# A change to a kernel

A Trainium2 kernel in Tile. Each change is traced through the code before it is run; then its result is given, and at the end why.

## The inputs

From the reference program:

~~~python
D_MODEL = 1024
BATCH = 1
SEQ = 256
DEPTH = 2
GRID_W = 64
CTX_LEN = 256
HEAD_DIM = 64
N_MIXERS = 4
GROUP_W = D_MODEL // N_MIXERS
HEADS = GROUP_W // HEAD_DIM
KV_HEADS_A = HEADS // 2
KV_HEADS_D = HEADS // 2
DIFF_DIM = HEAD_DIM // 2
WINDOW = 128
BLOCK_Q = 128
NA_ROWS = 8
NA_COLS = 16
ROPE_BASE = 10000.0
N_EXPERTS = 16
N_EXPERT_GROUPS = 4
EXPERTS_PER_GROUP = N_EXPERTS // N_EXPERT_GROUPS
TOP_K = 2
D_EXPERT = D_MODEL // 2
MOE_BLOCK = 256
ADA_CHUNKS = 6
EPS = 1e-6
NEG = -1e30
F32 = jnp.float32
COL_SIZES = (HEADS * HEAD_DIM, KV_HEADS_A * HEAD_DIM, KV_HEADS_A * HEAD_DIM,
             HEADS * HEAD_DIM, HEADS * HEAD_DIM, HEADS * HEAD_DIM,
             HEADS * 2 * DIFF_DIM, HEADS * 2 * DIFF_DIM, HEADS * HEAD_DIM,
             HEADS * HEAD_DIM, KV_HEADS_D * HEAD_DIM, KV_HEADS_D * HEAD_DIM)
D_IN = sum(COL_SIZES)
kernel_name = "hybrid_headgroup_diffusion_moe_trunk"
_drawn_inputs = setup_inputs
def setup_inputs(seed: int = 0) -> dict:
    key = jax.random.key(seed)
    ks = jax.random.split(key, 23)
    D = D_MODEL
    def nrm(k, shape, s):
        return jax.random.normal(k, shape, jnp.float32) * s
    def gain(k, shape):
        return 1.0 + 0.02 * jax.random.normal(k, shape, jnp.float32)
    return {
        "x": nrm(ks[0], (BATCH, SEQ, D), 1.0),
        "c": nrm(ks[1], (BATCH, D), 1.0),
        "ctx": nrm(ks[2], (BATCH, CTX_LEN, D), 1.0),
        "c_ctx": nrm(ks[3], (D,), 1.0),
        "ada_w": nrm(ks[4], (DEPTH, D, ADA_CHUNKS * D), 0.25 * D ** -0.5),
        "ada_b": nrm(ks[5], (DEPTH, ADA_CHUNKS * D), 0.02),
        "norm_mix_g": gain(ks[6], (DEPTH, D)),
        "norm_ffn_g": gain(ks[7], (DEPTH, D)),
        "w_in": nrm(ks[8], (DEPTH, D, D_IN), D ** -0.5),
        "qk_g_win": gain(ks[9], (DEPTH, 2, HEAD_DIM)),
        "qk_g_na": gain(ks[10], (DEPTH, 2, HEAD_DIM)),
        "qk_g_diff": gain(ks[11], (DEPTH, 2, DIFF_DIM)),
        "qk_g_gqa": gain(ks[12], (DEPTH, 2, HEAD_DIM)),
        "sink_win": nrm(ks[13], (DEPTH, HEADS), 0.5),
        "rpb_na": nrm(ks[14], (DEPTH, HEADS, 2 * NA_ROWS - 1, 2 * NA_COLS - 1), 0.1),
        "lambda_diff": nrm(ks[15], (DEPTH, 4, DIFF_DIM), 0.1),
        "out_gain": gain(ks[16], (DEPTH, D)),
        "w_out": nrm(ks[17], (DEPTH, D, D), D ** -0.5),
        "router_w": nrm(ks[18], (D, N_EXPERTS), D ** -0.5),
        "router_b": nrm(ks[19], (N_EXPERTS,), 0.01),
        "w_gate": nrm(ks[20], (DEPTH, N_EXPERTS, D, D_EXPERT), D ** -0.5),
        "w_up": nrm(ks[21], (DEPTH, N_EXPERTS, D, D_EXPERT), D ** -0.5),
        "w_down": nrm(ks[22], (DEPTH, N_EXPERTS, D_EXPERT, D), D_EXPERT ** -0.5),
    }
def setup_inputs(seed=0):
    import zlib
    import numpy as np
    out = dict(_drawn_inputs(seed))
    spreads = {}
    factors = {'norm_mix_g': 5.553,
     'norm_ffn_g': 3.436,
     'qk_g_win': 8.0,
     'qk_g_na': 8.0,
     'qk_g_diff': 8.0,
     'qk_g_gqa': 8.0,
     'sink_win': 8.0,
     'rpb_na': 6.792,
     'lambda_diff': 4.655,
     'out_gain': 8.0}
    for name, (base, spread) in spreads.items():
        noise = np.random.default_rng([zlib.crc32(name.encode()), seed]).standard_normal(out[name].shape)
        drawn = base * np.exp(spread * noise) if base else spread * noise
        out[name] = __import__('jax').numpy.asarray(drawn.astype(out[name].dtype))
    for name, factor in factors.items():
        out[name] = (out[name] * factor).astype(out[name].dtype)
    return out
~~~

## The kernel

This version passes the check below. Parts that the changes do not touch are left out, as marked.

~~~python
import math
from contextlib import ExitStack, nullcontext
import numpy as np
import concourse.bass as bass
import concourse.tile as tile
from concourse import mybir
from concourse.ap import dram_disjoint_views
from concourse.masks import make_identity
F32 = mybir.dt.float32
F32R = mybir.dt.float32r
F16 = mybir.dt.float16
BF16 = mybir.dt.bfloat16
I32 = mybir.dt.int32
AF = mybir.ActivationFunctionType
OP = mybir.AluOpType
AX = mybir.AxisListType
D = 1024
L = 2
# ... lines 19 to 21 left out
NE = 16
# ... lines 23 to 27 left out
NC = (0, 5)
ND = 1
NB = ((4, 5, 7, 3, 6, 8, 2, 1, 0), (1, 3, 4, 0, 5, 2, 6, 7, 8))
PK = dict(c=(0, 16), nmg=(16, 16), og=(32, 16), rw=(48, 128), nfg=(176, 16), ab=(192, 16))
PKN = 208
RW = dict(g=(0, 2 * 448), sink=(896, 8), rb=(904, 16), lam=(920, 256))
RWN = 1176
CN = dict(rope=(0, 2 * 192), bm=(384, 64))
# ... lines 36 to 42 stand in the diff
    nc = tc.nc
    ctx = ExitStack()
    V, S, G, PE = nc.vector, nc.scalar, nc.gpsimd, nc.tensor
    def pool(name, bufs=1, space=None, stack=None, side=None):
        kw = {} if space is None else dict(space=space)
        if side is not None:
# ... lines 49 to 56 left out
    def psum(tag):
        return ps.tile([128, 512], F32, name=tag, bufs=dict(mm=2, ada=1, tr=2, S=2, o=1)[tag])
    def pinned(ins):
        tc.keep_in_program_order(ins)
    def prefer(l, *by):
        return tc.high_priority(by[l])
    rots = dict()
    def psum_x(tag, l, n):
        if l == 0:
            return psum(tag)
        rots[tag] = rots.get(tag, 0) + 1
        return psum("ada" if rots[tag] % n == 0 else tag)
    jobs = []
# ... lines 70 to 76 stand in the diff
        rings[tag] = pl
        for i in range(len(order)):
            pl.tile([128, 2048], F32, name=f"w{tag}{i}", bufs=1)
        slots_free.extend((tag, i) for i in order)
        pump()
    def add_tile(tag, t):
        fixed[tag, 0] = t
        slots_free.append((tag, 0))
        pump()
    def slot(x):
        return fixed[x] if x in fixed else rings[x[0]].tile([128, 2048], F32, name=f"w{x[0]}{x[1]}", bufs=1)
    def drop_ring(tag):
        assert all(x[0] != tag for x in used)
        slots_free[:] = [x for x in slots_free if x[0] != tag]
    def stream(out, in_):
        with tc.issue_after(state["dma"]) if state["dma"] is not None else nullcontext():
            state["dma"] = nc.sync.dma_start(out, in_).ins
# ... lines 94 to 100 stand in the diff
            slots_free.remove(x)
            t = slot(x)
            tv = t.rearrange("p (k n) -> p k n", n=view)
            stream(tv, src.rearrange("(k p) n -> p k n", p=128))
            issued.append((nm, x, tv))
            state["emit"] += 1
# ... lines 107 to 114 stand in the diff
        for _ in range(n):
            slots_free.append(used.pop(0))
        pump()
    ada_q = []
    def jobs_ada(n):
        for _ in range(n):
            l, cg, k = ada_q.pop(0)
            jobs.append((f"ada{l}{cg}", 2048, a["ada_w"][l, 128 * k:128 * k + 128, 2048 * cg:2048 * cg + 2048]))
    for l in range(L):
# ... lines 124 to 127 left out
    order = [nm for g in GROUPS for nm in CHUNKS[g]]
    def job_in(l, nm):
        jobs.append((f"in{l}{nm}", 256, a["w_in"][l, :, CH[nm]:CH[nm] + 256]))
    for l in range(L):
        if l == 0:
            job_in(0, order[0])
            for j in range(4):
                for h in range(2):
# ... lines 136 to 142 stand in the diff
        for g in GROUPS:
            c0 = 128 * YC[g]
            jobs.append((f"out{l}{g}", 1024, a["w_out"][l, c0:c0 + 256]))
        for e in range(NE + 1):
            for hk in range(2):
                for nm in ("w_gate", "w_up"):
                    if e < NE:
                        jobs.append((f"e{l}", 512, a[nm][l, e, 512 * hk:512 * hk + 512]))
# ... lines 151 to 156 stand in the diff
    rw, cn, tri = tab[:, 0:RWN], tab[:, RWN:RWN + CNN], tab[:, RWN + CNN:RWN + CNN + 256]
    def pkv(nm):
        o, n = PK[nm]
        return pk[:, o:o + n]
    def rwv(nm):
        o, n = RW[nm]
        return rw[:, o:o + n]
    scr2 = const.tile([128, 2, 8, 32], F32, name="sc")
    sc, rwp = scr2[:, 0], scr2[:, 1]
    V.memset(sc, 0.0)
    e1 = small.tile([128, 16], F32, name="c_e", bufs=1)
    S.activation(e1, pkv("c"), AF.Exp, scale=-1.0)
    V.tensor_scalar(e1, e1, 1.0, None, op0=OP.add)
    V.reciprocal(e1, e1)
    V.tensor_mul(sc[:, :, 0:2], pkv("c").rearrange("p (k s) -> p k s", s=2), e1.rearrange("p (k s) -> p k s", s=2))
    X = {}
    def load_X(p, src, ts, dma):
        xx = p.tile([128, len(ts), D], F32, name=f"x{ts[0]}")
        for i, t in enumerate(ts):
            X[t] = xx[:, i]
            dma(X[t], src[128 * t:128 * t + 128])
# ... lines 178 to 194 left out
    def late_consts():
# ... lines 196 to 211 left out
        V.tensor_scalar(C["tri"][:, 0], iot, pcol, -NEG, op0=OP.is_gt, op1=OP.mult)
        V.tensor_scalar(C["tri"][:, 1], iot, pcol, -NEG, op0=OP.is_lt, op1=OP.mult)
# ... lines 214 to 217 left out
        for nm, n, b in (("rep64", 64, 0), ("rep32", 32, 64)):
# ... lines 219 to 226 left out
        for t in range(4):
            V.tensor_scalar(C["tid"][:, t, 0:1], pcol, 128.0 * t - 1024.0, None, op0=OP.add)
            V.tensor_scalar(C["tid"][:, t, 1:2], C["tid"][:, t, 0:1], 2.0, None, op0=OP.mult)
# ... lines 230 to 238 left out
        V.tensor_copy(C["rwp"][:, :, 0:16], pkv("rw").rearrange("p (k e) -> p k e", e=16))
        return C
    def rsqrt(out, x, d, c=1.0):
        V.tensor_scalar(x, x, 1.0 / (d * c * c), EPS / (c * c), op0=OP.mult, op1=OP.add)
        state["pow"] = G.tensor_tensor(out, x, mhalf[:x.shape[0], :x.shape[1]], op=OP.pow).ins
# ... lines 244 to 250 stand in the diff
            ab = acur["b"] = scr.tile([128, 512], F32, name="abr")
            G.memset(ab, 0.0)
            for s in range(2):
                nc.scalar.dma_start(ab[s:128:32], a["ada_b"][l, 2048 * cg:2048 * cg + 2048].rearrange("(c n) -> c n", c=4))
# ... lines 255 to 262 stand in the diff
        V.tensor_add(ab, pa, ab)
        if cg:
            for s in range(2):
                r0 = ((l * 2 + cg - 1) * 2 + s) * 4
                nc.scalar.dma_start(amd[r0:r0 + 4], ab[s:128:32])
        pt = psum("tr").rearrange("p (q n) -> p q n", n=128)
        for q in range(4):
            PE.transpose(pt[:, q], ab[:, 128 * q:128 * q + 128], ident)
        c0, c1, d0 = ((0, 4, 0), (2, 4, 16), (0, 2, 24))[cg]
        for s in range(2):
            V.tensor_copy(modT[l][:, s, d0:d0 + 4 * (c1 - c0)].rearrange("p (c q) -> p c q", q=4),
                          pt[:, :, 32 * c0 + s:32 * c1:32].rearrange("p q c -> p c q"))
    def ada_block(j, scr):
        pa = psum(("ada", "o")[j % 2])
        with tc.high_priority(200):
            for h in range(2):
                w = next_w(f"blk{j}")
                for k in range(8):
                    c = k % 4
                    PE.matmul(pa[32 * c:32 * c + 32, 256 * h:256 * h + 256], lhsT=sc[:, k], rhs=w[:, k], start=k < 4, stop=k >= 4)
                done_w()
        ab = scr.tile([128, 512], F32, name="abk", bufs=2)
        S.activation(ab, pa, AF.Copy)
# ... lines 286 to 294 left out
    def bcast(dst, l, s, which, dma=nc.scalar.dma_start):
        r0 = mod_row(l, s, which)
        dma(dst.rearrange("p (r n) -> p r n", r=2), amd[r0:r0 + 2].unsqueeze(0).to_broadcast([128, 2, 512]))
    T = {}
    lamt = const.tile([128, 4], F32, name="lamt")
    GA = dict(Aq=(0, 64), Ak=(64, 64), Dq=(128, 64), Dk=(192, 64), Cq=(256, 32), Ck=(288, 32), Bq=(320, 64), Bk=(384, 64))
# ... lines 301 to 307 left out
        for nm in (g + "q", g + "k"):
# ... lines 309 to 318 left out
    def lambdas(l):
# ... lines 320 to 323 left out
        V.tensor_reduce(lamt[:, 0:2], t, axis=AX.X, op=OP.add)
        S.activation(lamt[:, 0:2], lamt[:, 0:2], AF.Exp)
        V.tensor_sub(lamt[:, 2:3], lamt[:, 0:1], lamt[:, 1:2])
        V.tensor_scalar(lamt[:, 3:4], lamt[:, 2:3], lam_init, -1.0, op0=OP.add, op1=OP.mult)
        return lam_init
    def stat(t, scr):
        ss = small.tile([128, 2], F32, name="ss")
        junk = scr.tile([128, 512], F32, name="z", bufs=2).bitcast(BF16)
        S.activation(junk, X[t], AF.Square, accum_out=ss[:, 0:1])
        rsqrt(ss[:, 1:2], ss[:, 0:1], D)
        return ss[:, 1:2]
    def make_hT(l, hTh, hTl, scr, ready):
        gs = small.tile([128, 2, 8], F32, name="gs", bufs=1)
        for s in range(2):
            xns = []
            for t in (2 * s, 2 * s + 1):
                ready(t)
                r = stat(t, scr)
                xn = scr.tile([128, D], F32, name="xn", bufs=4)
                V.tensor_scalar(xn, X[t], r, None, op0=OP.mult)
                xns.append(xn)
            V.scalar_tensor_tensor(gs[:, s], modT[l][:, s, 8:16], 1.0, pkv("nmg")[:, 8 * l:8 * l + 8],
                                   op0=OP.add, op1=OP.mult)
            o = slice(256 * s, 256 * s + 256)
            for kp in range(4):
                pt = psum("tr").rearrange("p (k t n) -> p k t n", k=2, t=2)
                f = scr.tile([128, 2, 256], F32, name="hfull", bufs=2)
                for j in range(2):
                    k = 2 * kp + j
                    for t in range(2):
                        PE.transpose(pt[:, j, t], xns[t][:, 128 * k:128 * k + 128], ident)
                for j in range(2):
                    k = 2 * kp + j
                    S.activation(f[:, j], pt[:, j].rearrange("p t n -> p (t n)"), AF.Identity,
                                 bias=modT[l][:, s, k:k + 1], scale=gs[:, s, k:k + 1])
                hh = hTh[:, 2 * kp:2 * kp + 2, o]
                V.tensor_copy(hh, f)
                (V, G)[kp % 2].tensor_sub(hTl[:, 2 * kp:2 * kp + 2, o], f, hh.bitcast(F32))
    SC = 0.125
    cnt = dict(ev=0, lo=0)
# ... lines 364 to 369 left out
    def split_w(nm, pl, tag, bufs):
        w = next_w(nm)
# ... lines 372 to 379 left out
        done_w()
        return wp
    def products(acc, hT, wp, t, ks, first=True, last=True):
        hh, hl = hT
# ... lines 384 to 388 left out
    def begin(hT, scr, ws):
        hTh, hTl = hT
        gs = small.tile([128, 2, 8], F32, name="gs", bufs=1)
        xns = []
        def norm(t):
            r = stat(t, scr)
            xn = scr.tile([128, D], F32, name="xn", bufs=4)
            V.tensor_scalar(xn, X[t], r, None, op0=OP.mult)
            xns.append(xn)
        nm = order[0]
        wp = split_w(f"in0{nm}", ws, "ws", 5)
        pp = [psum("mm") for _ in range(2)]
        accs = [pp[t // 2][:, 256 * (t % 2):256 * (t % 2) + 256] for t in range(4)]
        for kp in range(4):
# ... lines 403 to 407 left out
            V.scalar_tensor_tensor(gs[:, :, o], modT[0][:, :, 8 + 2 * kp:10 + 2 * kp], 1.0,
                                   pkv("nmg")[:, o].unsqueeze(1).to_broadcast([128, 2, 2]), op0=OP.add, op1=OP.mult)
            for s in range(2):
# ... lines 411 to 420 left out
                hs = hTh[:, o, 256 * s:256 * s + 256]
                V.tensor_copy(hs, f)
                V.tensor_sub(hTl[:, o, 256 * s:256 * s + 256], f, hs.bitcast(F32))
            for t in range(4):
                products(accs[t], hT, wp, t, range(2 * kp, 2 * kp + 2), t % 2 == 0, t % 2 == 1)
        stream(rw, bass.AP(tensor=a["rows"].tensor, offset=a["rows"].offset, ap=[[0, 128], [1, RWN]]))
        stream(cn, a["cn"])
        return {nm: accs}
    class Mixer:
# ... lines 430 to 434 left out
        def project(self, nm, tiles, done):
            l = self.l
            begun = self.begun.pop(nm, None)
            if begun is None:
                with prefer(l, -70, 0):
                    wp = split_w(f"in{l}{nm}", self.ws, "ws", 5)
            n = ADAN[order.index(nm)] if l == 0 else 0
            for i, t in enumerate(tiles):
                if begun is None:
                    acc = psum_x("mm", l, 3)[:, 0:256]
                    products(acc, self.hT, wp, t, range(8))
# ... lines 446 to 449 left out
                if later is not None:
                    self.pending.append(later)
                for _ in range(n * (i + 1) // len(tiles) - n * i // len(tiles)):
                    ada_step(self.ada)
        def flush(self):
            while self.pending:
                self.pending.pop(0)()
        def heads(self, nm, g, nh, d, rope, isq, v=None):
            l, stg = self.l, self.stg
            tiles = list(range(4)) if (not isq or self.need_ctx) else [0, 1]
# ... lines 460 to 464 left out
            dst = [self.st.tile([128, 4, nq], F32R, name=tag, bufs=self.nst[tag]) for _ in range(units // 4)]
            def done(t, acc):
# ... lines 467 to 471 left out
                V.tensor_reduce(ss[:, :nh], sq.rearrange("p (h d) -> p h d", d=d), axis=AX.X, op=OP.add)
                if v is not None:
# ... lines 474 to 476 left out
                with prefer(self.l, -150, -100):
# ... lines 478 to 490 left out
                    V.scalar_tensor_tensor(u3, u3, -1.0 if isq else 1.0, r.unsqueeze(2).to_broadcast([128, nh, d]),
                                           op0=OP.mult, op1=OP.mult)
# ... lines 493 to 520 left out
            self.project(nm, tiles, done)
# ... lines 522 to 548 left out
        def soft(self, s, t, k0, key, h, z, scale=-1.0):
            nm = small.tile([128, 4], F32, name="nm")
# ... lines 551 to 554 left out
            if key == "B" and lat:
# ... lines 556 to 558 left out
                V.scalar_tensor_tensor(b3, b3, -1.0, cn[:, 384:448].unsqueeze(1).to_broadcast([128, 4, 64]),
                                       op0=OP.mult, op1=OP.add)
                V.tensor_add(s[:, 0:256], s[:, 0:256], bb)
            V.tensor_reduce(nm[:, 0:1], s[:, k0:512], axis=AX.X, op=OP.min)
# ... lines 563 to 576 left out
        def attend(self, key, st):
# ... lines 578 to 642 left out
            if key not in self.yT:
                n = 0 if self.need_ctx else GROUPS.index(key) % 2
# ... lines 645 to 648 left out
            for j in range(2):
                V.scalar_tensor_tensor(y[:, j], oT[:, 256 * j:256 * j + 256],
                                       pkv("og")[:, 8 * l + c0 + j:8 * l + c0 + j + 1],
                                       rb[:, 256 * j:256 * j + 256], op0=OP.mult, op1=OP.mult)
        def out_pass(self, keys, w, ts, gate, scr, eng):
            for t in ts:
                for h in range(2):
# ... lines 656 to 662 left out
                    x = X[t][:, 512 * h:512 * h + 512]
                    eng.tensor_add(x, x, z)
                yield t
    h2d = [dram.tile([512 - 256 * l, D], F32, name=f"h2d{l}") for l in range(L)]
    yd = [dram.tile([1024 - 512 * l, D], F32, name=f"yd{l}") for l in range(L)]
    x1d = dram.tile([256, D], F32, name="x1d")
    class Moe:
        order = staticmethod(pinned)
        def __init__(self, l, tiles, pers, scr):
            self.l, self.tiles, self.scr = l, tiles, scr
            nt = self.nt = len(tiles)
            CAP = self.CAP = CAPS[l]
            self.tiles_m = 4 if CAP > 64 else 2
            self.posm = pers.tile([128, nt, NE], F32, name="posm")
# ... lines 677 to 684 left out
            for s in range(ns):
                V.scalar_tensor_tensor(self.gs[:, s], modT[l][:, s, 24:32], 1.0, pkv("nfg")[:, 8 * l:8 * l + 8],
                                       op0=OP.add, op1=OP.mult)
# ... lines 688 to 699 left out
        def persistent(self, pers):
            nt, CAP = self.nt, self.CAP
            self.wts = pers.tile([128, nt, 2], F32, name="wts")
            self.idx_g = pers.tile([CAP, NE], I32, name="idxg")
            self.idx64 = pers.tile([128, NE], I32, name="idx64")
            self.idx32 = pers.tile([128, NE], I32, name="idx32") if CAP > 64 else None
            self.idv = pers.tile([128, nt, NE, 2], F16, name="idv")
            self.isl = pers.tile([128, 2, 2, NE], F32, name="isl")
            self.ydv = dram_disjoint_views(yd[self.l][:, :], 2 * NE)
            self.gb, self.sb = {}, {}
            l, scr = self.l, self.scr
            nfg = scr.tile([128, D], F32, name="h2", bufs=3)
            nc.scalar.dma_start(nfg, bass.AP(tensor=a["norm_ffn_g"].tensor, offset=a["norm_ffn_g"].offset + l * D,
                                             ap=[[0, 128], [1, D]]))
            for s in range(2):
                gb = self.gb[s] = scr.tile([128, D], F32, name=f"gb{s}")
                sb = self.sb[s] = scr.tile([128, D], F32, name=f"sb{s}")
                bcast(sb, l, s, 3)
                bcast(gb, l, s, 4)
                V.scalar_tensor_tensor(gb, gb, 1.0, nfg, op0=OP.add, op1=OP.mult)
        def keep(self, i, t, r, ex):
            h2 = self.scr.tile([128, D], F32, name="h2", bufs=3)
            nc.scalar.activation(h2, X[t], AF.Copy, scale=r)
            G.tensor_tensor(h2, h2, self.gb[t // 2], op=OP.mult)
            G.tensor_tensor(h2, h2, self.sb[t // 2], op=OP.add)
            nc.sync.dma_start(h2d[self.l][128 * i:128 * i + 128], h2)
        def token_tile(self, t):
            l, scr, i = self.l, self.scr, self.tiles.index(t)
# ... lines 728 to 730 left out
            for hk in range(2):
                pt = psum("tr").rearrange("p (q n) -> p q n", n=128)
                for k in range(4):
                    PE.transpose(pt[:, k], X[t][:, 512 * hk + 128 * k:512 * hk + 128 * k + 128], ident)
# ... lines 735 to 744 left out
            V.scalar_tensor_tensor(self.score[:, i], plt, r, self.cb[:, s], op0=OP.mult, op1=OP.add)
            ex = S.activation(self.score[:, i], self.score[:, i], AF.Exp, scale=-1.0)
            self.keep(i, t, r, ex.ins)
        def route(self):
# ... lines 749 to 756 left out
            def rank(src, g, nm):
# ... lines 758 to 762 left out
                V.tensor_reduce(rk, d, axis=AX.X, op=OP.add)
# ... lines 764 to 766 left out
            V.scalar_tensor_tensor(sel4, rk, 2.0, sel4, op0=OP.is_lt, op1=OP.mult)
            gsc = scr.tile([128, nt * 4], F32, name="gsc")
            V.tensor_reduce(gsc, sel4, axis=AX.X, op=OP.add)
# ... lines 770 to 775 left out
            for o, v, op in ((Mb, 2.0, OP.is_lt), (M, 2.0, OP.is_lt), (oh[:, 1], 1.0, OP.is_equal),
                             (oh[:, 0], 0.0, OP.is_equal))[:4 if CAP > 64 else 2]:
                ins = V.scalar_tensor_tensor(o.rearrange("p t (g x) -> p (t g) x", x=4), rk, v, grb, op0=op, op1=OP.mult).ins
            if self.late is not None:
                with tc.issue_after(ins):
# ... lines 781 to 786 left out
            V.scalar_tensor_tensor(posm, pp[:, :n16].rearrange("p (t e) -> p t e", e=16), 1.0, M, op0=OP.add, op1=OP.mult)
            self.tables(oh, M, pp)
        def tables(self, oh, M, pp):
# ... lines 790 to 797 left out
            def rest():
                V.tensor_mul(wv, oh, score.unsqueeze(1).to_broadcast([128, 2, nt, 16]))
                V.tensor_reduce(w2, wv, axis=AX.X, op=OP.add)
                V.tensor_add(wsum, w2[:, 0], w2[:, 1])
                V.reciprocal(wsum, wsum)
                V.tensor_mul(self.wts.rearrange("p t k -> p k t"), w2, wsum.unsqueeze(1).to_broadcast([128, 2, nt]))
                V.tensor_reduce(self.mx[:, 0:1], pp[:, n16:n16 + 16], axis=AX.X, op=OP.max)
                V.tensor_copy(self.mxi, self.mx[0:1, 0:1])
            self.rest = rest
        def slot_batch(self, e0, n, bank="o"):
# ... lines 808 to 816 left out
            def spread():
                pr = psum("S")
                self.order(PE.matmul(pr[:, 0:n], lhsT=C["rep64"][:CAP], rhs=dd[:CAP, :n], start=True, stop=True))
                V.tensor_scalar(self.idx64[:, c4], pr[:, 0:n], 2.0, C["half"][:, 0:1], op0=OP.mult, op1=OP.add)
                if CAP > 64:
                    self.order(PE.matmul(pr[:, 8:8 + n], lhsT=C["rep32"][:CAP], rhs=dd[:CAP, :n], start=True, stop=True))
                    V.tensor_scalar(self.idx32[:, c4], pr[:, 8:8 + n], 4.0, C["half"][:, 1:2], op0=OP.mult, op1=OP.add)
# ... lines 824 to 827 left out
        def start(self):
            spread = self.slot_batch(0, 2)
            self.gsl = []
            for i in range(2):
                gt = t4k.tile([128, D], F32, name="t4k", bufs=4)
# ... lines 833 to 837 left out
        def slots(self, n, pos_ap, idv_ap, p_i, scr):
            nt = self.nt
            for i in range(nt):
                o_ = scr.tile([128, 128], F16, name="ohs", bufs=16)
                V.tensor_scalar(o_[:, :n], iot1[:, :n], pos_ap(i), None, op0=OP.is_equal)
                self.order(PE.matmul(p_i, lhsT=o_[:, :n], rhs=idv_ap(i), start=i == 0, stop=i == nt - 1))
# ... lines 844 to 847 left out
        def scatter(self, ix, y, parts, view=None):
            yo = yd[self.l] if view is None else self.ydv[view]
# ... lines 850 to 852 left out
        def to_xT(self, gt, n):
            xT = self.p2.tile([128, 8, 128], F32, name="xT", bufs=2)[:, :, :n]
            for hk in range(2):
                pt = psum("tr").rearrange("p (q n) -> p q n", n=128)
                for k in range(4):
                    self.order(PE.transpose(pt[:, k, :n], gt[:n, 512 * hk + 128 * k:512 * hk + 128 * k + 128], ident[:n, :n]))
                evac(xT[:, 4 * hk:4 * hk + 4], pt[:, :, :n], every=2)
            return xT
        def tokens(self, e):
            xT = self.to_xT(self.gsl[e % 2], self.CAP)
            if e + 2 < NE:
                self.gather(self.gsl[e % 2][:self.CAP], self.idx_g[:, e + 2:e + 3])
            return xT
        def first(self, e, between=None):
            l, CAP = self.l, self.CAP
            xT = self.xt.pop(e)
            pa = psum("mm")
            pb = psum(("ada", "o")[e % 2]) if CAP > 64 else None
            for hk in range(2):
                w = [next_w(f"e{l}"), next_w(f"e{l}")]
                for k in range(4):
                    for c in range(self.tiles_m):
                        m = 128 // self.tiles_m
                        t = c % (64 // m)
                        self.order(PE.matmul(pa[m * c:m * c + m], lhsT=xT[:, 4 * hk + k, m * t:m * t + m],
                                             rhs=w[m * c // 64][:, k], start=hk == 0 and k == 0, stop=hk == 1 and k == 3))
                if CAP > 64:
                    for k in range(4):
                        for c in range(4):
                            self.order(PE.matmul(pb[32 * c:32 * c + 32, 0:256], lhsT=xT[:, 4 * hk + k, 64:96],
                                                 rhs=w[c // 2][:, k, 256 * (c % 2):256 * (c % 2) + 256],
                                                 start=hk == 0 and k == 0, stop=hk == 1 and k == 3))
                done_w(2)
                if hk == 0 and between is not None:
                    between()
            return pa, pb
        def tk(self):
            t = t4k.tile([128, D], F32, name="t4k", bufs=4)
            self.sg2 = t[64:128, 0:256]
            return t[0:64, 0:512], t[0:64, 512:1024]
        def wide(self):
            t = t4k.tile([128, D], F32, name="t4k", bufs=4)
            return t[:, 0:512], t[:, 512:1024]
        def hidden(self, pa, pb):
            p2 = self.p2
            sg, h = self.tk()
            S.activation(sg, pa[0:64], AF.Silu)
            V.tensor_mul(h, sg, pa[64:128])
            pt = psum("tr").rearrange("p (q n) -> p q n", n=64)
            n = 4
            for k in range(4):
                self.order(PE.transpose(pt[:, k], h[:, 128 * k:128 * k + 128], ident[0:64, 0:64]))
            if pb is not None:
# ... lines 906 to 908 left out
                for k in range(2):
                    self.order(PE.transpose(pt[:, 4 + k], h2[:, 128 * k:128 * k + 128], ident[0:64, 0:64]))
                n = 6
            hT = p2.tile([128, 8 if self.CAP > 64 else 4, 64], F32, name="hT", bufs=2 if self.CAP > 64 else 1)
            S.activation(hT[:, :n], pt[:, :n], AF.Copy)
            self.hT = hT
        def second(self, e):
# ... lines 916 to 923 stand in the diff
                        m = 128 // self.tiles_m
# ... lines 925 to 938 stand in the diff
            for i, h in ((0, slice(0, 512)), (1, slice(512, 768)))[:2 if self.CAP > 64 else 1]:
                S.activation(g[:, h], self.g5[1][:, h], AF.Copy, scale=self.isl[:, i, 1, e:e + 1])
                V.scalar_tensor_tensor(g[:, h], self.g5[0][:, h], self.isl[:, i, 0, e:e + 1], g[:, h],
                                       op0=OP.mult, op1=OP.add)
            return g
        def store(self, e, py, py2):
# ... lines 945 to 949 left out
            if py2 is not None:
                y2 = p2.tile([128, 256], F32, name="y2", bufs=2)
                V.tensor_mul(y2, py2[:, 0:256], g[:, 512:768])
                self.scatter(self.idx32[:, e:e + 1], y2, 4, 2 * e + 1)
        def experts(self, p2):
            self.p2, self.xt = p2, {}
            self.start()
            self.fetch(0)
# ... lines 958 to 963 stand in the diff
            return self.slot_batch(e + 4, 4, "S") if e % 4 == 0 and e + 4 < NE else None
        def fetch(self, e):
            if e < NE:
                self.xt[e] = self.tokens(e)
        def next(self, e, p):
            def between():
# ... lines 970 to 972 left out
                if spread is not None:
                    spread()
                self.rows_back()
            if e + 1 < NE:
# ... lines 977 to 980 left out
        def overflow(self):
            l, nt, CAP, p2 = self.l, self.nt, self.CAP, self.p2
            state["dma"] = None
            v = nc.values_load(self.mxi[:1, :1], min_val=0, max_val=512)
            with tc.If(v > CAP):
                ecol = p2.tile([128, 1], F32, name="ecol")
                V.memset(ecol, 0.0)
                with tc.For_i(0, NE, 1) as ei:
                    eq = p2.tile([128, 16], F32, name="eq")
                    V.tensor_scalar(eq, iot[:, 0:16], ecol, None, op0=OP.is_equal)
                    V.tensor_scalar(ecol, ecol, 1.0, None, op0=OP.add)
                    pe_ = p2.tile([128, nt, 16], F32, name="pe_")
                    eqb = eq.unsqueeze(1).to_broadcast([128, nt, 16])
                    V.tensor_mul(pe_, self.posm, eqb)
                    pos = p2.tile([128, nt], F32, name="pos")
                    V.tensor_reduce(pos, pe_, axis=AX.X, op=OP.add)
                    idc = p2.tile([128, nt, 2], F16, name="idc")
                    for k in range(2):
                        V.tensor_mul(pe_, self.idv[:, :, :, k], eqb)
                        idf = p2.tile([128, nt], F32, name="idf")
                        V.tensor_reduce(idf, pe_, axis=AX.X, op=OP.add)
                        V.tensor_copy(idc[:, :, k], idf)
                    for b in range(-(-(128 * nt - CAP) // 128)):
                        posb = p2.tile([128, nt], F32, name="posb")
                        V.tensor_scalar(posb, pos, -float(CAP + 128 * b), None, op0=OP.add)
                        pi = psum("o")
                        self.slots(128, lambda i: posb[:, i:i + 1], lambda i: idc[:, i], pi[:, 0:2], p2)
                        ix = p2.tile([128, 2], I32, name="ix")
                        V.tensor_add(ix, pi[:, 0:2], C["offs"])
                        self.gather(self.gsl[0], ix[:, 0:1])
                        y = self.general(ei, self.to_xT(self.gsl[0], 128))
                        for c in range(2):
                            h = slice(512 * c, 512 * c + 512)
                            z = p2.tile([128, 512], F32, name="y", bufs=2)
                            for s, op in enumerate((OP.is_lt, OP.is_ge)):
                                ms = p2.tile([128, 1], F32, name="ms")
                                V.tensor_scalar(ms, ix[:, 1:2], 512.0, None, op0=op)
                                g = p2.tile([128, 512], F32, name="wk", bufs=2)
                                r = mod_row(l, s, 5) + c
                                nc.sync.dma_start(g, amd[r:r + 1].to_broadcast([128, 512]))
                                if s:
                                    V.scalar_tensor_tensor(z, g, ms, z, op0=OP.mult, op1=OP.add)
                                else:
                                    V.tensor_scalar(z, g, ms, None, op0=OP.mult)
                            V.tensor_mul(y[:, h], y[:, h], z)
                        self.scatter(ix[:, 1:2], y, 1)
        def general(self, ei, xT):
# ... lines 1028 to 1033 left out
                    nc.sync.dma_start(wk, a[nm][l, bass.ds(ei, 1), 128 * k:128 * k + 128].rearrange("e p n -> p e n"))
                    PE.matmul(pg, lhsT=xT[:, k], rhs=wk[:, 0], start=k == 0, stop=k == 7)
                pgs.append(pg)
            sg, h = self.wide()
            S.activation(sg, pgs[0], AF.Silu)
            V.tensor_mul(h, sg, pgs[1])
            pt = psum("tr").rearrange("p (q n) -> p q n", n=128)
            for k in range(4):
                PE.transpose(pt[:, k], h[:, 128 * k:128 * k + 128], ident)
            hT = p2.tile([128, 4, 128], F32, name="hT", bufs=2)
            S.activation(hT, pt, AF.Copy)
            y = p2.tile([128, D], F32, name="yo")
            for hf in range(2):
                py = psum("S")
                for f in range(4):
                    wk = p2.tile([128, 1, 512], F32, name="wk", bufs=2)
                    nc.sync.dma_start(wk, a["w_down"][l, bass.ds(ei, 1), 128 * f:128 * f + 128,
                                                      512 * hf:512 * hf + 512].rearrange("e p n -> p e n"))
# ... lines 1052 to 1065 stand in the diff
            self.tw = self.twp[:, :, 0:3 * NE].rearrange("p t (e x) -> p t e x", x=3)
            self.wsum = pers.tile([128, self.nt], F32, name="wsum")
            self.h2s = {}
        def keep(self, i, t, r, ex):
            hi, lo = self.h2s[i] = [t4k.tile([128, D], F32R, name="t4k", bufs=4) for _ in range(2)]
            def late():
                V.scalar_tensor_tensor(lo, X[t], r, hi.bitcast(F32), op0=OP.mult, op1=OP.subtract)
            with tc.issue_after(ex):
                S.activation(hi, X[t], AF.Copy, scale=r)
# ... lines 1075 to 1077 left out
        def modulated(self, xT, px, d):
            sc, sh = self.gs[:, 0, d:d + 1], modT[self.l][:, 0, 16 + d:17 + d]
            if d % 2:
                V.tensor_scalar(xT, px, sc, sh, op0=OP.mult, op1=OP.add)
            else:
                S.activation(xT, px, AF.Identity, bias=sh, scale=sc)
        def tables(self, oh, M, pp):
# ... lines 1085 to 1087 left out
            for t in range(nt):
                G.tensor_scalar(tw[:, t, :, 0], iot[:, 0:16], 0.0, C["tok"][:, t:t + 1], op0=OP.mult, op1=OP.add)
            G.tensor_copy(self.twp[:, :, 3 * NE:], tw[:, :, 0, 0:1])
            ms = scr2[:, 0, 0:nt, 0:NE]
            V.tensor_mul(ms, M, self.score)
            V.tensor_reduce(self.mx[:, 0:1], pp[:, n16:n16 + 16], axis=AX.X, op=OP.max)
            def rest():
                V.tensor_reduce(wsum, ms, axis=AX.X, op=OP.add)
                V.reciprocal(wsum, wsum)
                V.tensor_mul(ms, ms, wsum.unsqueeze(2).to_broadcast([128, nt, 16]))
                V.tensor_copy(tw[:, :, :, 1], ms)
                V.tensor_sub(tw[:, :, :, 2], ms, tw[:, :, :, 1].bitcast(F32))
                V.tensor_copy(self.mxi, self.mx[0:1, 0:1])
            self.rest = rest
# ... lines 1102 to 1110 left out
        def batch(self, e0):
            p2, nt, n, OH = self.p2, self.nt, 4, self.OH
            xT = p2.tile([128, 8, 64 * n], F32, name="xTb")
            for dp in range(4):
                px = psum(("tr", "mm")[dp % 2]).rearrange("p (d n) -> p d n", d=2)
                for j in range(2):
                    d = 2 * dp + j
                    for i in range(2 * nt):
                        self.order(PE.matmul(px[:, j].rearrange("p (e x) -> p e x", x=64),
# ... lines 1120 to 1125 left out
        def weights(self, e0):
            p2, nt, n, OH = self.p2, self.nt, 4, self.OH
            pw = psum("S")
            for e in range(n):
                for t in range(nt):
                    self.order(PE.matmul(pw[:, 8 * e:8 * e + 4], lhsT=OH[t][:, e].rearrange("p c x -> p (c x)"),
# ... lines 1132 to 1135 left out
            V.tensor_reduce(sw[:, :, 1:2], pv[:, :, 1:3], axis=AX.X, op=OP.add)
# ... lines 1137 to 1145 left out
        def wide(self):
            t = self.p2.tile([128, D], F32, name="sgh")
            return t[:, 0:512], t[:, 512:1024]
        def store(self, e, py, py2):
# ... lines 1150 to 1156 left out
            V.scalar_tensor_tensor(y, py, sw[:, 1:2], self.gate, op0=OP.mult, op1=OP.mult)
# ... lines 1158 to 1161 left out
            def add():
                for t in range(nt):
                    for c in range(2):
                        self.order(PE.matmul(self.acc[t, c], lhsT=oT[:, t], rhs=ys[:, c], start=False, stop=e == NE - 1))
            self.todo.append(add)
        def rows_back(self):
            while self.todo:
                self.todo.pop(0)()
        def experts(self, p2):
# ... lines 1171 to 1178 left out
            for (t, c), acc in self.acc.items():
                self.order(PE.matmul(acc, lhsT=ident, rhs=X[t][:, 512 * c:512 * c + 512], start=True, stop=False))
            self.rest()
            self.weights(0)
            add_tile("x", xx.rearrange("p t n -> p (t n)"))
            for e in range(NE):
                more = e % 4 == 2 and e + 2 < NE
# ... lines 1186 to 1193 left out
        def finish(self, p2):
            self.p2 = p2
            x = slot([y for y in slots_free if y[0] == "a"][0])
            for t in range(self.nt):
                X[t] = x[:, D * t:D * t + D]
                for c in range(2):
                    h = slice(512 * c, 512 * c + 512)
                    if c:
                        V.tensor_copy(X[t][:, h], self.acc[t, c])
                    else:
                        S.activation(X[t][:, h], self.acc[t, c], AF.Copy)
            self.overflow()
            for t in range(self.nt):
                (nc.sync, nc.scalar)[t].dma_start(a["out"][128 * t:128 * t + 128], X[t])
        def overflow(self):
            nt, CAP, p2 = self.nt, self.CAP, self.p2
            state["dma"] = None
            v = nc.values_load(self.mxi[:1, :1], min_val=0, max_val=512)
            with tc.If(v > CAP):
                ecol = p2.tile([128, 1], F32, name="ecol")
                V.memset(ecol, 0.0)
                with tc.For_i(0, NE, 1) as ei:
# ... lines 1216 to 1222 left out
                    V.tensor_reduce(pos[:, :, 0], pe_, axis=AX.X, op=OP.add)
                    V.tensor_add(pe_, self.tw[:, :, :, 1].bitcast(F32), self.tw[:, :, :, 2].bitcast(F32))
                    V.tensor_mul(pe_, pe_, eqb)
                    V.tensor_reduce(pos[:, :, 1], pe_, axis=AX.X, op=OP.add)
                    for b in range(-(-(128 * nt - CAP) // 128)):
# ... lines 1228 to 1242 left out
                        for t in range(nt):
                            V.tensor_scalar(OH[t], OH[t], pos[:, t, 1:2], None, op0=OP.mult)
# ... lines 1245 to 1248 left out
                            for c in range(2):
# ... lines 1250 to 1257 left out
                                V.tensor_add(X[t][:, h], X[t][:, h], z)
# ... lines 1259 to 1262 left out
    for l in range(L):
        need_ctx = l < L - 1
        tiles = list(range(4)) if need_ctx else [0, 1]
        P, Q = sides[l], sides[1 - l]
# ... lines 1267 to 1269 left out
        hp = pool(f"hT{l}", stack=stP, side=P)
        hT = [hp.tile([128, 8, 512], F32R, name=f"hT{i}") for i in range(2)]
        ws = pool(f"ws{l}", stack=stP, side=P)
        stg = pool(f"stg{l}", stack=stP, side=P)
        with ExitStack() as st4:
            hs = pool(f"hs{l}", stack=st4, side=P)
            begun = {}
            if l == 0:
# ... lines 1278 to 1284 stand in the diff
            stM.close()
            stX.close()
            add_ring(pool("ringd", side=Q), "d", range(ND))
        lam_init = lambdas(l)
        tables(l, GROUPS[0])
        m = Mixer(l, need_ctx, lam_init)
        m.hT, m.ada, m.begun = hT, ap_, begun
# ... lines 1292 to 1294 left out
        m.nst = dict(st=5) if need_ctx else dict(st=3, stq=3)
        m.nPT = 3 if need_ctx else 2
        for g, g1 in zip(GROUPS, GROUPS[1:]):
            m.chunks(g)
            with tc.issue_after(state["pow"]):
# ... lines 1300 to 1305 left out
        dma = stream if NC[l] else nc.scalar.dma_start
        stX = ExitStack()
        xx = load_X(pool(f"X{l}", stack=stX, side=P), a["xc"] if l == 0 else x1d, tiles, dma)
# ... lines 1309 to 1311 left out
        scr = pool(f"op{l}", stack=stR, side=P)
        gate = {}
        for s in range(len(tiles) // 2):
            gate[s] = scr.tile([128, D], F32, name=f"gate{s}") if need_ctx else t4k.tile([128, D], F32, name="t4k", bufs=4)
            bcast(gate[s], l, s, 2, dma)
        add_ring(ring_c, "c", range(NC[l]))
        moe = (Moe if l < L - 1 else MoeOnChip)(l, tiles, pers, scr)
# ... lines 1319 to 1323 left out
        w = {k: next_w(f"out{l}{k}") for k in GROUPS[:-1]}
        for _ in m.out_pass(GROUPS[:-1], w, tiles, gate, scr, G):
            pass
        done_w(3)
        w = {g: next_w(f"out{l}{g}")}
        for t in m.out_pass((g,), w, tiles, gate, scr, V):
            moe.token_tile(t)
        done_w()
        moe.route()
        if l < L - 1:
            moe.rest()
        stR.close()
        if l == L - 1:
            add_tile("t", tab)
        stM = ExitStack()
        p2 = pool(f"moe{l}", stack=stM, side=P)
        if l < L - 1:
            moe.g5 = {}
            for s in range(len(tiles) // 2):
                g = moe.g5[s] = p2.tile([128, 768], F32, name=f"g5{s}")
# ... lines 1344 to 1347 left out
                    nc.sync.dma_start(g[32 * c:32 * c + 32, 512:768],
                                        amd[r + c // 2:r + c // 2 + 1, 256 * (c % 2):256 * (c % 2) + 256].to_broadcast([32, 256]))
        else:
            moe.gate = p2.tile([128, 512], F32, name="gh")
            for c in range(2):
# ... lines 1353 to 1361 stand in the diff
        if l == L - 1:
            moe.finish(pool("ov", side=Q))
        if l < L - 1:
            fin = pool(f"fin{l}", stack=stM, side=P)
    stM.close()
# ... lines 1367 to 1393 left out
def _layout(i):
# ... lines 1395 to 1401 left out
    for nm, src in (("nmg", "norm_mix_g"), ("nfg", "norm_ffn_g")):
# ... lines 1403 to 1408 left out
    rows = np.zeros((RWN,), np.float32)
    for l in range(2):
        rows[448 * l:448 * l + 448] = np.concatenate([
            g["qk_g_win"][l].ravel(), g["qk_g_gqa"][l].ravel(), g["qk_g_diff"][l].ravel(), g["qk_g_na"][l].ravel()])
    rows[896:904] = g["sink_win"].ravel()
    rows[904:920] = g["router_b"]
    rows[920:1176] = g["lambda_diff"].ravel()
    o["rows"] = rows
# ... lines 1417 to 1431 left out
    for nm in ("ada_w", "ada_b", "w_in", "w_gate", "w_up", "w_down", "norm_ffn_g"):
# ... lines 1433 to 1444 left out
_NAMES = ["xc", "pk", "rows", "cn", "rpbt", "ada_w", "ada_b", "w_in", "w_out", "norm_ffn_g", "w_gate", "w_up", "w_down"]
def kernel(**inputs):
# ... lines 1447 to 1456 left out
    args["out"] = nc.dram_tensor("out_0_dram", (SEQ, D), F32, kind="ExternalOutput").ap()
# ... lines 1458 to 1460 left out
    return r.results[0]["out_0_dram"].reshape(1, SEQ, D)
~~~

## The check

Each version is built for the chip and then run in the instruction-level simulator with its race detector on. The run must end, and the outputs must be finite and agree with the reference within bounds. A version can fail by a data race, a semaphore race, a deadlock, NaN or inf, wrong values, a read of memory that it has not written, or a refusal by the build. The simulator fills memory that was never written with NaN and refuses most reads of bytes that still belong to an earlier tile. Tile gives a tile its slot at its first write; tiles of one tag take their slots in the order in which the code first writes them, while other ready work may be reordered; a deadlock over slots is found when the kernel is built.

## Change 1, to the kernel above

~~~diff
--- before.py
+++ after.py
@@ -36,7 +36,8 @@
 CNN = 448
 GROUPS = ("C", "B", "A", "D")
 CHUNKS = dict(A=("Aq", "Akv"), B=("Bq", "Bk", "Bv"), C=("Cq", "Ck", "Cv"), D=("Dq", "Dkv"))
-ADAN = (0, 3, 5, 5, 4, 4, 5, 5, 4, 5)
+ADAN = (0, 3, 4, 4, 3, 4, 4, 3, 3, 4)
+LATE = ("ada12",)
 CH = dict(Aq=0, Akv=256, Bq=512, Bk=768, Bv=1024, Cq=1280, Ck=1536, Cv=1792, Dq=2048, Dkv=2304)
 YC = dict(A=0, B=2, C=4, D=6)
 def body(tc, a, dbg=None):
@@ -70,7 +71,7 @@
     slots_free = []
     rings = {}
     fixed = {}
-    state = dict(emit=0, dma=None)
+    state = dict(emit=0, dma=None, held=())
     issued = []
     used = []
     def add_ring(pl, tag, order):
@@ -94,7 +95,9 @@
     def pump():
         while slots_free and state["emit"] < len(jobs):
             nm, view, src = jobs[state["emit"]]
-            xs = [y for y in slots_free if y[0] == "a" or nm[0] in "eo"]
+            if nm in state["held"]:
+                break
+            xs = [y for y in slots_free if (y[0] == "b" if nm in LATE else y[0] == "a" or nm[0] in "eo")]
             if not xs:
                 break
             x = xs[0]
@@ -107,8 +110,7 @@
     def next_w(nm):
         if not issued:
             pump()
-        n, tag, t = issued.pop(0)
-        assert n == nm, (n, nm)
+        n, tag, t = issued.pop([x[0] for x in issued].index(nm))
         used.append(tag)
         return t
     def done_w(n=1):
@@ -136,7 +138,7 @@
                     c0 = 1024 * h + 256 * j
                     jobs.append((f"blk{j}", 256, a["ada_w"][0, :, c0:c0 + 256]))
         for i, nm in enumerate(order):
-            if l or i:
+            if i:
                 job_in(l, nm)
             if l == 0:
                 jobs_ada(ADAN[i])
@@ -151,6 +153,10 @@
             for hk in range(2):
                 if e:
                     jobs.append((f"e{l}", 1024, a["w_down"][l, e - 1, 256 * hk:256 * hk + 256]))
+            if l == 0 and e == NE - 1:
+                job_in(1, order[0])
+        if l == 0:
+            jobs_ada(8)
     pk = const.tile([128, PKN], F32, name="pk")
     nc.scalar.dma_start(pk, a["pk"])
     tab = const.tile([128, 2048], F32, name="tab")
@@ -244,7 +250,7 @@
     modT = [const.tile([128, 2, 32], F32, name=f"modT{l}") for l in range(L)]
     amd = dram.tile([32, 512], F32, name="amd")
     acur = {}
-    def ada_step(scr):
+    def ada_step(scr, order=lambda ins: None):
         l, cg, k = ada_run.pop(0)
         if k == 0:
             acur["p"] = psum("ada")
@@ -255,8 +261,8 @@
         pa, ab = acur["p"], acur["b"]
         w = next_w(f"ada{l}{cg}")
         for c in range(4):
-            PE.matmul(pa[32 * c:32 * c + 32], lhsT=sc[:, k], rhs=w[:, 0, 512 * c:512 * c + 512],
-                      start=k == 0, stop=k == 7)
+            order(PE.matmul(pa[32 * c:32 * c + 32], lhsT=sc[:, k], rhs=w[:, 0, 512 * c:512 * c + 512],
+                            start=k == 0, stop=k == 7))
         done_w()
         if k < 7:
             return
@@ -916,8 +922,7 @@
             l, hT = self.l, self.hT
             py = psum("S")
             py2 = psum("S") if self.CAP > 64 else None
-            for hf in range(2):
-                wd = next_w(f"e{l}")
+            def main(hf, wd):
                 for g in range(2):
                     f = 2 * hf + g
                     for c in range(self.tiles_m):
@@ -925,14 +930,26 @@
                         t, h = c % (64 // m), 512 * (m * c // 64)
                         self.order(PE.matmul(py[m * c:m * c + m], lhsT=hT[:, f, m * t:m * t + m], rhs=wd[:, g, h:h + 512],
                                              start=f == 0, stop=f == 3))
-                if py2 is not None:
-                    for g in range(2):
-                        f = 2 * hf + g
-                        for c in range(4):
-                            self.order(PE.matmul(py2[32 * c:32 * c + 32, 0:256],
-                                                 lhsT=hT[:, 4 + f % 2, 32 * (f // 2):32 * (f // 2) + 32],
-                                                 rhs=wd[:, g, 256 * c:256 * c + 256], start=f == 0, stop=f == 3))
-                done_w()
+            def rest(hf, wd):
+                for g in range(2):
+                    f = 2 * hf + g
+                    for c in range(4):
+                        self.order(PE.matmul(py2[32 * c:32 * c + 32, 0:256],
+                                             lhsT=hT[:, 4 + f % 2, 32 * (f // 2):32 * (f // 2) + 32],
+                                             rhs=wd[:, g, 256 * c:256 * c + 256], start=f == 0, stop=f == 3))
+            if py2 is not None and e == NE - 1:
+                wd = [next_w(f"e{l}") for _ in range(2)]
+                for part in (main, rest):
+                    for hf in range(2):
+                        part(hf, wd[hf])
+                done_w(2)
+            else:
+                for hf in range(2):
+                    wd = next_w(f"e{l}")
+                    main(hf, wd)
+                    if py2 is not None:
+                        rest(hf, wd)
+                    done_w()
             self.store(e, py, py2)
         def gates(self, e):
             g = self.p2.tile([128, 768], F32, name="gsel", bufs=2)
@@ -958,6 +975,8 @@
             p = self.first(0, lambda: self.fetch(1))
             for e in range(NE):
                 q = self.next(e, p)
+                if e == NE - 1:
+                    self.overflow()
                 self.second(e)
                 p = q
         def later_slots(self, e):
@@ -1052,14 +1071,17 @@
                     PE.matmul(py, lhsT=hT[:, f], rhs=wk[:, 0], start=f == 0, stop=f == 3)
                 V.tensor_copy(y[:, 512 * hf:512 * hf + 512], py)
             return y
-        def combine(self, t, scr):
-            yy = scr.tile([128, 2, D], F32, name="yy", bufs=3)
+        def rows(self, scr):
+            self.yy = {}
+            for t in self.tiles:
+                yy = self.yy[t] = scr.tile([128, 2, D], F32, name="yy", bufs=4)
+                for k in range(2):
+                    stream(yy[:, k], yd[self.l][256 * t + k:256 * t + 256:2])
+        def combine(self, t):
             for k in range(2):
-                stream(yy[:, k], yd[self.l][256 * t + k:256 * t + 256:2])
-            for k in range(2):
-                V.scalar_tensor_tensor(X[t], yy[:, k], self.wts[:, t, k:k + 1], X[t], op0=OP.mult, op1=OP.add)
+                V.scalar_tensor_tensor(X[t], self.yy[t][:, k], self.wts[:, t, k:k + 1], X[t], op0=OP.mult, op1=OP.add)
             if t < 2:
-                nc.sync.dma_start(x1d[128 * t:128 * t + 128], X[t])
+                nc.scalar.dma_start(x1d[128 * t:128 * t + 128], X[t])
     class MoeOnChip(Moe):
         def persistent(self, pers):
             self.twp = pers.tile([128, self.nt, 3 * NE + 1], F32R, name="tw")
@@ -1278,7 +1300,10 @@
                 load_X(hs, a["xc"], range(4), nc.scalar.dma_start)
                 begun = begin(hT, hs, ws)
             else:
-                make_hT(l, *hT, hs, lambda t: moe.combine(t, fin))
+                moe.rows(fin)
+                state["held"] = ()
+                pump()
+                make_hT(l, *hT, hs, moe.combine)
         if l == 0:
             C.update(late_consts())
         else:
@@ -1353,9 +1378,12 @@
                 r = mod_row(l, 0, 5) + c
                 nc.scalar.dma_start(moe.gate[64 * c:64 * c + 64], amd[r:r + 1].to_broadcast([64, 512]))
         with ExitStack() as stE:
+            if l < L - 1:
+                state["held"] = tuple(f"in1{nm}" for nm in order[1:])
             moe.experts(pool(f"moee{l}", stack=stE, side=P))
             if l < L - 1:
-                moe.overflow()
+                for _ in range(8):
+                    ada_step(moe.p2, pinned)
         drop_ring("c")
         drop_ring("b")
         stB.close()
~~~

### Trace

1. Hunks in order.
 - `ADAN` becomes (0,3,4,4,3,4,4,3,3,4), and `LATE = ("ada12",)` is new.
 - `state` gains `held`. `pump` breaks on held names and gives LATE jobs only "b" slots.
 - `next_w` takes the first issued entry of the asked name, not the head.
 - `in1`+`order[0]` moves in front of the last `w_down` pair of layer 0. Eight ada jobs go to the end of layer 0's list.
 - `ada_step` takes an `order` hook around its matmuls (PSUM "ada").
 - `second` splits into `main` and `rest`. The last expert holds two weight slots (PSUM "S", two banks).
 - `overflow` moves in front of `second(15)`.
 - `rows` streams all `yy` tiles (tag "yy", 3 to 4 bufs). `combine` only accumulates, and the `x1d` store moves to the scalar queue.
 - The layer loop calls `rows`, clears `held` and pumps. Eight pinned `ada_step(moe.p2, pinned)` calls replace the old overflow call.

2. Do the ada counts balance? The old sum is 0+3+5+5+4+4+5+5+4+5 = 40. The new sum is 0+3+4+4+3+4+4+3+3+4 = 32, and `jobs_ada(8)` makes 40. `project` consumes n per chunk, 32 in all, and the new loop takes 8. Forty steps are five groups of eight k. The lines filling `ada_q` and `ada_run` are left out. If they run in (l, cg) order, the last eight are (1,2), which is what `LATE` names.

3. Job list for layer 1. `if i:` drops `job_in(1, order[0])` from the normal place, and `if l == 0 and e == NE - 1` adds it after the down weights of expert 14. Layer 0's own i=0 job is still added by the separate `job_in(0, order[0])`. Each name therefore occurs once.

4. Can `next_w` miss a name? Near the end of layer 0 the order is gate/up 15, down 14, in1Cq, down 15 twice, ada12 eight times, then held in1 jobs. in1Cq needs an "a" slot and can block the line while only "b" is free. By `second(15)`, however, every earlier expert weight has passed `done_w`, so "a" slots are free, and `done_w` itself calls `pump`. Down 15 is then issued behind in1Cq, and `[x[0] for x in issued].index(nm)` skips over in1Cq. The asked name is present.

5. Slots of ada12. Ring "b" has nine slots. If down 15 sits on two of them, seven ada12 jobs are issued at once. `done_w(2)` frees two and pumps the eighth before the first `ada_step`. The middle and last steps find their weights. Since `used` grows in order of use, `used.pop(0)` frees the right slot even though `issued` is read out of order.

6. `drop_ring("b")` follows the eight steps. Each calls `done_w`, so `used` holds no "b". No issued entry sits on "b" either, because the jobs behind ada12 match `held` and `pump` breaks. in1Cq keeps its "a" slot until layer 1 projects it.

7. Does releasing `held` strand anything? `state["held"] = ()` is followed by `pump()`, before any in1 name except Cq is wanted. Those jobs use "a", as before.

8. Bytes read by the late ada steps. `lhsT=sc[:, k]` is `scr2[:, 0]`. The printed writers are the setup (`V.memset(sc, 0.0)` and the `tensor_mul`) and layer 1's `ms = scr2[:, 0, 0:nt, 0:NE]`, which comes later. `C["rwp"]` is given 32-wide rows by the other half, `scr2[:, 1]`. Layer 0's `tables` is partly left out, so a reuse there cannot be judged; nothing printed overwrites `sc`.

9. PSUM of the late steps. `psum("ada")` was last taken as `pb` of expert 14, which `hidden` reads before the last expert. The four c outputs start at partitions 0, 32, 64 and 96, so each `start` clears its own quadrant's bits, as the Trainium skill states for the zero region on trn2. Steps k=1..7 add. `G.memset(ab, 0.0)` fills SBUF, legal for GpSimd, and `ab` is read only after it.

10. Consumers of group (1,2). It writes `modT[1]` columns 24 to 31 and `amd` rows 24 to 31. Printed reads of these columns are in layer 1's MoE setup, and `make_hT` reads only columns 0 to 15. The move stays ahead of use.

11. Overflow before `second(15)`: does it destroy `self.hT`? `general` binds a local `hT`, so `self.hT` survives. Tag "hT" has two slots in layer 0 (`CAP > 64`). Expert 15's tile holds one across the If, and expert 14's is released by `second(14)`. The unrolled b blocks each need one at a time. Tile takes a slot from the free ones, so block b+1 reuses block b's after its matmuls. No block needs expert 15's slot.

12. Other tags in overflow. `gsl[0]` was last read by the tokens of expert 14, and no further gather is due. "xT" is free once the weights of `first(15)` have been multiplied. "t4k" has four buffers, with two for `gsl` and rotating ones for `tk`/`wide`. "S" is free after `store(14)`, and "o" held `pb` of expert 15 until `hidden(15)`. The lines of `next` that call `hidden` are left out, but `second` reads `self.hT` straight afterwards, which requires that `hidden` has run.

13. DRAM `yd`: overflow scatters the whole `yd`, and expert 15 scatters views 30 and 31 afterwards. Tile tracks write after write. The tokens of overflow are positions above CAP, so the rows differ from expert 15's kept rows. The later `yd` reads follow both in program order.

14. `overflow` sets `state["dma"] = None`. `stream` then uses `nullcontext`, and the `done_w(2)` in `second(15)` sets it anew outside the If. No edge from outside points to a missing instruction.

15. Pinned matmuls now follow a pinned one inside the For body. Layer 1's pinned experts already followed it in the earlier version, so the crossing is not a new form.

16. `second(15)`: `main` for hf 0 and 1 gives f=0..3 on `py` with start at f==0 and stop at f==3, and `rest` does the same on `py2`. `hT[:, 4 + f % 2, 32 * (f // 2):...]` is unchanged. The two tiles are separate banks, and the sums have the same terms.

17. `rows`: four tiles with two [128, 1024] streams each, all written before any `combine`. Four buffers hold four tiles; three would have blocked the sync queue. `make_hT` calls `ready(t)` with t = 0..3, and `self.yy[t]` exists for each. `moe` is still layer 0's object there. The `x1d` store waits on the vector result and is read later through a tracked tile.

18. Space: "yy" grows by 8 KiB in `fin0`, and "abr" adds 2 KiB to `moee0`. By the time "yy" is written, the 72 KiB of ring "b" and the expert pool are closed. The full total cannot be formed, because the size of ring "a" is not printed.

19. No printed line gives a failure. The riskiest new access is the read of expert 15's `self.hT` after the overflow block. The local `hT` in `general` and the free second slot close it. The remaining doubt is the unprinted space total and unprinted uses of `scr2`. The forecast is a pass.

Verdict before the run: it passes the check (chance of passing: 77 in 100).

### Result

The version deadlocked.

~~~text
DeadlockException: Deadlock detected!
Tile hT_7448 (needed by I-7326, BassTileConditionalBlock from kernel.py::1004) is waiting for a slot of tag 'hT' (without tag= or offset=, a tile's tag is its name) of pool 'moee0' (bufs=2); only 1 of that tag's slots is held (by hT_7310), but this control-flow block can't start until as many are free as its body uses.
Tile wb4_7987 (needed by I-7988, InstDMACopy from kernel.py::94) is waiting for a slot of tag 'wb4' (without tag= or offset=, a tile's tag is its name) of pool 'ringb0' (bufs=1); all of that tag's slots are held by wb4_7040.
If the tiles on a line above must be live at the same time, raise bufs= for their tag or give some of them another tag.
  line 1486, in kernel: with _tile.TileContext(nc) as tc:
~~~

## Trying a fix

The first line of the message says the conditional block needs `hT_7448` from tag 'hT' of 'moee0': two slots, one held by `hT_7310`, and the block starts only when all the slots its body uses are free. Step 11 counted one. The body reaches `general`, whose `hT` has `bufs=2` and is written once per unrolled `b` block. With `self.overflow()` moved before `self.second(e)`, expert 15's `self.hT` is written before the block and read after it, so each waits for the other. `wb4_7987` likely follows: `wb4_7040` awaits the same `second`. The repair must take `general` off the tag. A third buffer costs space and might be counted into the body too; the `sg` half of `wide` is dead after the `tensor_mul` and has the right size.

~~~diff
--- before.py
+++ after.py
@@ -1060,5 +1060,5 @@
             for k in range(4):
                 PE.transpose(pt[:, k], h[:, 128 * k:128 * k + 128], ident)
-            hT = p2.tile([128, 4, 128], F32, name="hT", bufs=2)
+            hT = sg.rearrange("p (q n) -> p q n", n=128)
             S.activation(hT, pt, AF.Copy)
             y = p2.tile([128, D], F32, name="yo")
~~~

The block now asks for no slot of tag 'hT', so expert 15's tile can stay live across it, and `second(15)` then frees `wb4_7040`. No bytes are added. The tile of `wide` lives until the down matmuls of its block; tag "t4k" has four slots and one `gsl` tile is used inside, which leaves enough. The write to `sg` follows its last read by a tracked dependence. A second fault in the unprinted lines or over `yd` views remains possible. Chance of passing: 77 in 100.

The patched version passed the check.

The run confirms that taking `general` off tag 'hT' cures the deadlock with `overflow` still ahead of `second(15)`; the patched version was not run on a chip. That `second(15)` frees `wb4_7040` is stated flatly in the forecast, but no printed line names that slot's reader. The patch gives up the early release of the `wide` tile, now kept through the down matmuls. The forecast's "must" is too strong: besides another tag, the message offers raising `bufs=`. No printed line shows whether the inputs make `v > CAP`, so the run may not have executed the patched lines.

## Why change 1 failed

The message states the rule: a control-flow block "can't start until as many are free as its body uses". `If` is scheduled as a discrete unit, and here both slots of tag 'hT', which its body uses, must be free at its entry. The matmuls that would release the held tile come after the block in the code. They cannot pass it: `general` and `second(15)` both take `psum("S")`, and tiles of one tag are first written in code order. They and the transposes of `to_xT` in the body also go through `self.order`, which calls `keep_in_program_order`.

In the passing kernel `moe.overflow()` stood after `moe.experts(...)`, so every `self.hT` had been read.

On a chip. The build stops while the instructions are being ordered, so no program exists and nothing reaches a chip.

The trace in hindsight. Step 11 went wrong. It saw two slots with one held by expert 15, then closed on "each need one at a time" and "No block needs expert 15's slot". That treats the body's tiles as taking slots one by one, as straight-line code would. The line `with tc.If(v > CAP):` should have prompted a count for the whole body at its entry.

Step 15 looked at pinned matmuls across the body and stopped at the form being familiar; it did not ask whether they keep `second(15)` behind the block. Step 12 looked at which slots of the other tags are free, but did not count them against the whole body's need; the patched version passes with those tags' buffer counts unchanged. Step 19 named the right read and closed it with the faulty argument.

To carry over. When a control-flow block moves ahead of the last read of a live tile, compare for each shared tag the slots the whole body uses with those free at its entry, and check whether the read that releases the held tile is ordered behind the block.
